# A change to a kernel

A Trainium2 kernel in Tile. Each change is traced through the code before it is run; then its result is given, and at the end why.

## The inputs

From the reference program:

~~~python
D_MODEL = 1024
BATCH = 1
SEQ = 1024
DEPTH = 1
GLA_HEADS = 4
GLA_DK = 64
GLA_DV = 128
GLA_GATE_RANK = 16
GLA_GATE_TEMP = 16.0
GLA_CHUNK = 64
SWA_HEADS = 8
SWA_KV_HEADS = 2
SWA_HEAD_DIM = 64
SWA_WINDOW = 128
SWA_BLOCK = 128
PEER_HEADS = 8
PEER_N_KEYS = 128
PEER_N_EXPERTS = PEER_N_KEYS * PEER_N_KEYS
PEER_QUERY_DIM = 256
PEER_TOPK = 16
PEER_TOKEN_BLOCK = 128
RMS_EPS = 1e-6
GLA_QK_WIDTH = GLA_HEADS * GLA_DK
GLA_WIDTH = GLA_HEADS * GLA_DV
SWA_WIDTH = SWA_HEADS * SWA_HEAD_DIM
SWA_KV_WIDTH = SWA_KV_HEADS * SWA_HEAD_DIM
MIX_WIDTH = GLA_WIDTH + SWA_WIDTH
IN_WIDTH = 2 * GLA_QK_WIDTH + GLA_WIDTH + GLA_GATE_RANK + GLA_WIDTH + SWA_WIDTH + 2 * SWA_KV_WIDTH
kernel_name = "hymba_gla_swa_peer_adaln"
_drawn_inputs = setup_inputs
def setup_inputs(seed: int = 0) -> dict:
    key = jax.random.key(seed)
    ks = jax.random.split(key, 24)
    f32 = jnp.float32
    n = lambda k, shape, sc: (jax.random.normal(k, shape, f32) * sc)
    gain = lambda k, shape: 1.0 + 0.02 * jax.random.normal(k, shape, f32)
    half = PEER_QUERY_DIM // 2
    return {
        "x": n(ks[0], (BATCH, SEQ, D_MODEL), 1.0),
        "c": n(ks[1], (BATCH, D_MODEL), 1.0),
        "w_ada": n(ks[2], (DEPTH, D_MODEL, 6 * D_MODEL), 0.5 * D_MODEL ** -0.5),
        "b_ada": n(ks[3], (DEPTH, 6 * D_MODEL), 0.02),
        "norm1_g": gain(ks[4], (DEPTH, D_MODEL)),
        "norm2_g": gain(ks[5], (DEPTH, D_MODEL)),
        "w_in": n(ks[6], (DEPTH, D_MODEL, IN_WIDTH), D_MODEL ** -0.5),
        "w_gla_alpha": n(ks[7], (DEPTH, GLA_GATE_RANK, GLA_QK_WIDTH), GLA_GATE_RANK ** -0.5),
        "b_gla_alpha": n(ks[8], (DEPTH, GLA_QK_WIDTH), 0.1),
        "gla_norm_g": gain(ks[9], (DEPTH, GLA_WIDTH)),
        "swa_sinks": n(ks[10], (DEPTH, SWA_HEADS), 0.5),
        "swa_norm_g": gain(ks[11], (DEPTH, SWA_WIDTH)),
        "w_out": n(ks[12], (DEPTH, MIX_WIDTH, D_MODEL), MIX_WIDTH ** -0.5),
        "w_peer_q": n(ks[13], (DEPTH, D_MODEL, PEER_HEADS * PEER_QUERY_DIM), D_MODEL ** -0.5),
        "peer_keys_1": n(ks[14], (DEPTH, PEER_N_KEYS, half), half ** -0.5),
        "peer_keys_2": n(ks[15], (DEPTH, PEER_N_KEYS, half), half ** -0.5),
        "peer_u": n(ks[16], (DEPTH, PEER_N_EXPERTS, D_MODEL), D_MODEL ** -0.5),
        "peer_v": n(ks[17], (DEPTH, PEER_N_EXPERTS, D_MODEL), 0.2),
        "final_g": gain(ks[18], (D_MODEL,)),
    }
def setup_inputs(seed=0):
    import zlib
    import numpy as np
    out = dict(_drawn_inputs(seed))
    spreads = {}
    factors = {'norm1_g': 7.195,
     'norm2_g': 64.0,
     'b_gla_alpha': 8.0,
     'gla_norm_g': 22.964,
     'swa_sinks': 200.0,
     'swa_norm_g': 64.0,
     'final_g': 26.028}
    for name, (base, spread) in spreads.items():
        noise = np.random.default_rng([zlib.crc32(name.encode()), seed]).standard_normal(out[name].shape)
        drawn = base * np.exp(spread * noise) if base else spread * noise
        out[name] = __import__('jax').numpy.asarray(drawn.astype(out[name].dtype))
    for name, factor in factors.items():
        out[name] = (out[name] * factor).astype(out[name].dtype)
    return out
~~~

## The kernel

This version passes the check below. Lines that stand in the diff are not repeated here, as marked.

~~~python
from contextlib import ExitStack
import concourse.bass as bass
import concourse.tile as tile
from concourse import mybir
from concourse._compat import with_exitstack
from concourse.masks import make_identity
F = mybir.dt.float32
R = mybir.dt.float32r
U32 = mybir.dt.uint32
U8 = mybir.dt.uint8
BF = mybir.dt.bfloat16
AF = mybir.ActivationFunctionType
AL = mybir.AluOpType
PSUM = bass.MemoryType.PSUM
DRAM = bass.MemoryType.DRAM
X = mybir.AxisListType.X
S = 1024
D = 1024
NB = S // 128
GT = 512
GB = GT // 128
NG = S // GT
LEVELS = (64, 32, 16, 8, 4, 2, 1)
NL = len(LEVELS) + 1
PAIRS = (0, 4, 1, 5, 2, 6, 3, 7)
LOW = -3.0e38
def bc(ap, shape):
# ... lines 28 to 46 stand in the diff
    V.memset(mhalf, -0.5)
    x1d = [dp.tile([128, D], F, name=f"x1d{b}", tag=f"x1d{b}") for b in range(NB)]
    h2d = [dp.tile([8, 128, GT], F, name=f"h2d{g}", tag=f"h2d{g}") for g in range(NG)]
    badaT = cst("badaT", [128, 48])
    SP.dma_start(badaT, b_adaT)
    g1c = cst("g1c", [128, 8])
    SP.dma_start(g1c, g1T)
    g2c = cst("g2c", [128, 8])
    SP.dma_start(g2c, g2T)
    baT = cst("baT", [128, 2])
    SP.dma_start(baT, b_alphaT)
    gcat = cst("gcat", [128, 8])
    SP.dma_start(gcat, gcatT)
    sink = cst("sink", [128, 8])
    SP.dma_start(sink, sinks[0:1, :].to_broadcast([128, 8]))
    walpha = cst("walpha", [16, 256])
    SP.dma_start(walpha, w_alpha)
# ... lines 64 to 70 stand in the diff
            t = w4t("wada")
            SP.dma_start(t, w_adaT[j])
            V.tensor_tensor_reduce(out=t, in0=t, in1=cact, scale=1.0, scalar=badaT[:, j:j + 1], op0=AL.mult, op1=AL.add,
                                   accum_out=modT[:, j:j + 1])
    def row_of(dst, part):
        rep = w4t("rep", [128, 8, 128])
        V.tensor_copy(rep, bc(modT[:, part * 8:part * 8 + 8].unsqueeze(2), [128, 8, 128]))
        for half in range(2):
            p = pst("row")
# ... lines 80 to 102 stand in the diff
        return w4.tile(list(shape), dt, name=name, tag="w4")
    def rstd_of(src, n, name):
        junk = w4t("junk")
        ss = sm.tile([128, 1], F, name=name + "s", tag="ss", bufs=6)
        A.activation(junk[:, :n], src, AF.Square, accum_out=ss)
        v = sm.tile([128, 1], F, name=name + "v", tag="sv", bufs=6)
        V.tensor_scalar(out=v, in0=ss, scalar1=1.0 / n, scalar2=1e-6, op0=AL.mult, op1=AL.add)
        r = sm.tile([128, 1], F, name=name + "r", tag="sr", bufs=6)
        GP.tensor_tensor(r, v, mhalf[:, 0:1], AL.pow)
        return r
    def split_w(src, kn, width, tag="w"):
        hl = wp.tile([128, 2, kn, width], R, name="whl", tag="whl", bufs=3)
        A.activation(hl[:, 0], src, AF.Copy)
        V.tensor_tensor(hl[:, 1], src, hl[:, 0], AL.subtract)
        return hl
    def load_chunk(w, ci):
        res = []
        for hk in range(2):
            raw = wp.tile([128, 4, 256], F, name="wraw", tag="wraw", bufs=2)
            SP.dma_start(raw, w[ci, hk])
            res.append(split_w(raw, 4, 256))
        return res
    def mm3(p, lh, rh, first, last):
        PE.matmul(p, lhsT=lh[0], rhs=rh[0], start=first, stop=False)
        PE.matmul(p, lhsT=lh[0], rhs=rh[1], start=False, stop=False)
        PE.matmul(p, lhsT=lh[1], rhs=rh[0], start=False, stop=last)
    def proj_T(ch, hT, mt, evac):
        p = pst("pT")
        for k in range(8):
            w = ch[k // 4]
            cs = slice(mt * 128, mt * 128 + 128)
            mm3(p, (w[:, 0, k % 4, cs], w[:, 1, k % 4, cs]), (hT[:, 0, k], hT[:, 1, k]), k == 0, k == 7)
        evac(p)
    def proj_tok(ch, hT, b, evac):
        p = pst("pK")
        for k in range(8):
            w = ch[k // 4]
            ts = slice(b * 128, b * 128 + 128)
            mm3(p[:, :256], (hT[:, 0, k, ts], hT[:, 1, k, ts]), (w[:, 0, k % 4], w[:, 1, k % 4]), k == 0, k == 7)
        evac(p[:, :256])
    def transpose_split(blocks, hT, k, mul, add=None, spill=None):
        p = pst("tr")
        for i, a in enumerate(blocks):
            PE.transpose(p[:, i * 128:(i + 1) * 128], a, ident)
        t = w2.tile([128, GT], F, name="trt", tag="w2")
        if add is None:
            V.tensor_scalar(out=t, in0=p, scalar1=mul, scalar2=None, op0=AL.mult)
        else:
            V.tensor_scalar(out=t, in0=p, scalar1=mul, scalar2=add, op0=AL.mult, op1=AL.add)
        A.activation(hT[:, 0, k], t, AF.Copy)
        V.tensor_tensor(hT[:, 1, k], t, hT[:, 0, k], AL.subtract)
        if spill is not None:
            SP.dma_start(spill, t)
    def prelude(g):
        t0 = g * GT
        xn = []
        for b in range(GB):
            xt = w4t("xt")
            SP.dma_start(xt, x[t0 + b * 128:t0 + b * 128 + 128, :])
            r = rstd_of(xt, D, "n1")
            V.tensor_scalar(out=xt, in0=xt, scalar1=r, scalar2=None, op0=AL.mult)
            xn.append(xt)
        if g == 0:
            cact = w4t("cact")
            SP.dma_start(cact, c[0:1, :].to_broadcast([128, D]))
            A.activation(cact, cact, AF.Silu)
# ... lines 169 to 175 stand in the diff
        kg = w4t("kg", [128, 2, GT])
        ks2 = hp.tile([128, 128 + GT], F, name="ks2", tag="ks2", bufs=2)
        vs2 = hp.tile([128, 1 + GB, 128], F, name="vs2", tag="vs2", bufs=2)
        if g:
            V.tensor_copy(ks2[:, :128], prev[0][:, GT:])
            V.tensor_copy(vs2[:, 0], prev[1][:, GB])
        prev[:] = [ks2, vs2]
        alr = hp.tile([16, GT], F, name="alr", tag="alr")
        for ci in (0, 1, 4):
            ch = load_chunk(w_in, ci)
            for mt in range(2):
                if ci == 0:
                    proj_T(ch, hT, mt, lambda p, mt=mt: A.activation(qg[:, mt], p, AF.Copy, scale=0.125))
                elif ci == 1:
# ... lines 190 to 197 stand in the diff
        for i in range(2):
            p = pst("z")
            PE.matmul(p, lhsT=walpha[:, i * 128:(i + 1) * 128], rhs=alr, start=True, stop=True)
            zm = w2.tile([128, GT], F, name="zm", tag="w2")
            V.tensor_scalar(out=zm, in0=p, scalar1=baT[:, i:i + 1], scalar2=0.0, op0=AL.add, op1=AL.min)
            za = w2.tile([128, GT], F, name="za", tag="w2")
            A.activation(za, p, AF.Abs, bias=baT[:, i:i + 1])
# ... lines 205 to 211 stand in the diff
            for mt in range(2):
# ... lines 213 to 224 stand in the diff
        if g == 0:
            mod_part(cact, 2)
            mod_part(cact, 3)
# ... lines 228 to 234 stand in the diff
        ST = [w4t(f"ST{i}", [128, GB, 2, 128]) for i in range(2)]
        for i in range(2):
            V.memset(ST[i], 0.0)
        qf, kf, bf = (t.rearrange("p i t -> p (i t)") for t in (qg, kg, bcum))
        for li in range(NL):
            if li < len(LEVELS):
                m = LEVELS[li]
                e = w4t("e")
                ev, bv, qv, kv = (t.rearrange("p (s u) -> p s u", u=2 * m) for t in (e, bf, qf, kf))
                n = 2 * GT // (2 * m)
                ref = bc(bv[:, :, m - 1:m], [128, n, m])
                V.tensor_tensor(ev[:, :, m:], bv[:, :, m:], ref, AL.subtract)
                V.tensor_tensor(ev[:, :, :m], ref, bv[:, :, :m], AL.subtract)
                A.activation(e, e, AF.Exp, scale=1.0 / 16)
                V.tensor_tensor(ev[:, :, m:], ev[:, :, m:], qv[:, :, m:], AL.mult)
                V.tensor_tensor(ev[:, :, :m], ev[:, :, :m], kv[:, :, :m], AL.mult)
                ek = eq = e.rearrange("p (i t) -> p i t", i=2)
            else:
                ek, eq = kg, qg
            for bp in range(GB // 2):
                pp = [pst(f"lv{i}") for i in range(2)]
                for b in (2 * bp, 2 * bp + 1):
                    cols = slice(b * 128, b * 128 + 128)
                    for h in range(4):
                        rows = slice((h % 2) * 64, (h % 2) * 64 + 64)
# ... lines 260 to 266 stand in the diff
        blast = bcum.rearrange("p i (b t) -> p (i b) t", t=128)[:, :, 127:128]
        dec = sm.tile([128, 2 * GB], F, name="dec", tag="dec")
        A.activation(dec.unsqueeze(2), blast, AF.Exp, scale=1.0 / 16)
        V.tensor_tensor(eb, eb, qf, AL.mult)
        kb = w4t("kb")
        V.tensor_tensor(kb.rearrange("p (b t) -> p b t", t=128), bc(blast, [128, 2 * GB, 128]),
                        bf.rearrange("p (b t) -> p b t", t=128), AL.subtract)
        A.activation(kb, kb, AF.Exp, scale=1.0 / 16)
        V.tensor_tensor(kb, kb, kf, AL.mult)
        eb = eb.rearrange("p (i t) -> p i t", i=2)
        kb = kb.rearrange("p (i t) -> p i t", i=2)
        for b in range(GB):
            cols = slice(b * 128, b * 128 + 128)
            po2 = [pst(f"po{i}") for i in range(2)]
            pos = [po2[h % 2][:, (h // 2) * 128:(h // 2) * 128 + 128] for h in range(4)]
            for h in range(4):
# ... lines 283 to 289 stand in the diff
            kt = w2.tile([128, 256], F, name="kt", tag="w2")
            A.activation(kt, pk[:, :256], AF.Copy)
            pu = pst("pu")
            for h in range(4):
# ... lines 294 to 300 stand in the diff
            for h in range(4):
                A.activation(junk[:, h * 128:(h + 1) * 128], pos[h], AF.Square, accum_out=ss[:, h:h + 1])
            V.tensor_scalar(out=ss, in0=ss, scalar1=1.0 / 128, scalar2=1e-6, op0=AL.mult, op1=AL.add)
            rr = sm.tile([128, 4], F, name="grr", tag="grr")
            GP.tensor_tensor(rr, ss, mhalf, AL.pow)
            for h in range(4):
                hc = slice(h * 128, h * 128 + 128)
                gt = rg[b // 2][:, b % 2, hc]
                V.scalar_tensor_tensor(out=gt, in0=pos[h], scalar=rr[:, h:h + 1], in1=gt, op0=AL.mult, op1=AL.mult)
        cs_ = [w4t(f"cs{i}", [128, 2, 512]) for i in range(2)]
        for b in range(GB):
            blk = g * GB + b
            cols = slice(b * 128, b * 128 + 128)
            k0 = 128 if blk == 0 else 0
            W = 256 - k0
            po = pst("so")
            mx = sm.tile([128, 8], F, name="mx", tag="mx")
            sume = sm.tile([128, 8], F, name="sume", tag="sume")
            for hb in range(2):
                sc = w4t("sc", [128, 4, 256])
                pp = [pst(f"sp{v}") for v in range(2)]
                for u in range(2):
                    for v in range(2):
                        rows = slice(v * 64, v * 64 + 64)
                        PE.matmul(pp[v][:, u * 256:u * 256 + W], lhsT=qs[hb][rows, u, cols],
                                  rhs=ks2[rows, b * 128 + k0:b * 128 + 256], start=True, stop=True)
# ... lines 327 to 333 stand in the diff
                V.tensor_scalar(out=nm, in0=mx[:, hs], scalar1=-1.0, scalar2=None, op0=AL.mult)
                for u in range(4):
                    A.activation(sc[:, u, :W], sc[:, u, :W], AF.Exp, bias=nm[:, u:u + 1], accum_out=sume[:, hb * 4 + u:hb * 4 + u + 1])
                nk = W // 128
                pT = w4t("pT", [128, 8, 128])
                for u2 in range(2):
                    pp = pst("pp")
                    for u in range(2):
                        for kk_ in range(nk):
                            o = (u * nk + kk_) * 128
                            PE.transpose(pp[:, o:o + 128], sc[:, u2 * 2 + u, kk_ * 128:(kk_ + 1) * 128], ident)
                    A.activation(pT[:, u2 * 4:u2 * 4 + 2 * nk], pp[:, :256 * nk].rearrange("p (a t) -> p a t", t=128), AF.Copy)
                for u in range(4):
                    h = PAIRS[hb * 4 + u]
                    for kk_ in range(nk):
                        kvc = (h // 4) * 64
                        PE.matmul(po[:, h * 64:h * 64 + 64], lhsT=pT[:, (u // 2) * 4 + (u % 2) * nk + kk_],
                                  rhs=vs2[:, b + 2 - nk + kk_, kvc:kvc + 64], start=kk_ == 0, stop=kk_ == nk - 1)
            es = sm.tile([128, 8], F, name="es", tag="es")
            V.tensor_tensor(es, sink, mx, AL.subtract)
            A.activation(es, es, AF.Exp)
            V.tensor_tensor(es, es, sume, AL.add)
            V.reciprocal(es, es)
            ow = w2.tile([128, 512], F, name="ow", tag="w2")
            V.tensor_tensor(ow.rearrange("p (k j d) -> p j k d", k=2, j=4), po.rearrange("p (k j d) -> p j k d", k=2, j=4),
# ... lines 359 to 365 stand in the diff
            transpose_split([src[b // 2][:, b % 2, kc] for b in range(GB)], cT_, k, gcat[:, k:k + 1])
        ys = [w4t(f"y{b}") for b in range(GB)]
        for ci in range(4):
# ... lines 369 to 375 stand in the diff
            SP.dma_start(xt, x[blk * 128:blk * 128 + 128, :])
            V.tensor_tensor(xt, xt, ys[b], AL.add)
# ... lines 378 to 390 stand in the diff
            for mt in range(2):
                proj_T(ch, h2T, mt, lambda p, mt=mt: A.activation(qT[:, mt], p, AF.Copy))
# ... lines 393 to 454 stand in the diff
        h2 = gp.tile([128, 8, 128], F, name="h2l", tag="g")
        GP.dma_start(h2, h2d[g][:, :, b * 128:b * 128 + 128].rearrange("k p t -> p k t"))
        h2p = pg.tile([128, D], F, name="h2p", tag="h2p")
        for k in range(8):
            PE.transpose(h2p[:, k * 128:(k + 1) * 128], h2[:, k], ident)
        a = sm.tile([128, 128], F, name="acts", tag="acts")
        for j in range(128):
            u = gp.tile([128, D], F, name="u", tag="g")
            GP.indirect_dma_start(out=u, out_offset=None, in_=peer_u, in_offset=bass.IndirectOffsetOnAxis(ap=exi[:, j:j + 1], axis=0))
            V.tensor_tensor_reduce(out=u, in0=u, in1=h2p, scale=1.0, scalar=0.0, op0=AL.mult, op1=AL.add, accum_out=a[:, j:j + 1])
# ... lines 465 to 471 stand in the diff
        po = pg.tile([128, D], F, name="peer", tag="peer")
        for r in range(4):
# ... lines 474 to 515 stand in the diff
    f32 = np.float32
    cols = lambda v: np.ascontiguousarray(v.reshape(-1, 128).T)
    wa = w_ada[0]
    w_adaT = np.ascontiguousarray(wa.T).reshape(48, 128, D)
    wi = w_in[0]
    o = np.cumsum([0, 256, 256, 512, 16, 512, 512, 128, 128])
# ... lines 522 to 528 stand in the diff
    bias = np.where(((dist >= 0) & (dist < 128))[None], -slopes[:, None, None] * dist, -1e30)[list(PAIRS)]
    i = np.arange(128)
    lvl = np.zeros((128, NL, 128), f32)
    for n, m in enumerate(LEVELS):
        lvl[:, n] = (i[:, None] // (2 * m) == i[None] // (2 * m)) & (i[:, None] % (2 * m) < m) & (i[None] % (2 * m) >= m)
    lvl[:, NL - 1] = np.eye(128)
    return dict(
# ... lines 536 to 543 stand in the diff
    from concourse.bass_utils import run_bass_kernel_spmd
    ins = layout(**{k: np.asarray(v) for k, v in inputs.items()})
    nc = bacc.Bacc("TRN2", target_bir_lowering=False, num_devices=1)
    arrays, args = {}, []
    for name in _INS:
        a = np.ascontiguousarray(ins[name])
# ... lines 550 to 556 stand in the diff
~~~

## The check

Each version is built for the chip and then run in the instruction-level simulator with its race detector on. The run must end, and the outputs must be finite and agree with the reference within bounds. A version can fail by a data race, a semaphore race, a deadlock, NaN or inf, wrong values, a read of memory that it has not written, or a refusal by the build. The simulator fills memory that was never written with NaN and refuses most reads of bytes that still belong to an earlier tile. Tile gives a tile its slot at its first write; tiles of one tag take their slots in the order in which the code first writes them, while other ready work may be reordered; a deadlock over slots is found when the kernel is built. The race detector takes semaphore waits and drains, with what follows from them, as order. Queue order serves between TensorE's matmuls and transposes, except in the row-tile case below; on another engine it does not order a compute instruction's write after an earlier compute instruction's read, whatever the distance. It also counts as data races, when nothing orders them, two engines on one PSUM bank and 32-partition quadrant, reads included; two matmuls from different row tiles of one tiling mode into one bank and quadrant; and two Pool instructions in which different Q7 cores both read or both write the same 16 partitions, the cores being counted from each operand's start partition. A wait on an engine's compute instruction covers its earlier compute instructions. Most reads of SBUF or PSUM bytes last written under another tensor's name are refused, padding included.

## Change 1, to the kernel above

~~~diff
--- before.py
+++ after.py
@@ -28,19 +28,20 @@
     return ap.to_broadcast(list(shape))
 @with_exitstack
 def hymba_peer_kernel(ctx, tc, x, c, w_adaT, b_adaT, g1T, g2T, w_in, w_alpha, b_alphaT,
-                      gcatT, sinks, w_out, w_q, keysT, peer_u, peer_v, final_g, c_bias, c_lvl, c_iota, out):
+                      gcatT, sinks, w_out, w_q, keysT, peer_u, peer_uT, peer_v, final_g, c_bias, c_lvl, c_iota, c_low, out):
     nc = tc.nc
     V, A, PE, SP, GP = nc.vector, nc.scalar, nc.tensor, nc.sync, nc.gpsimd
     cp = ctx.enter_context(tc.tile_pool(name="cp", bufs=1))
     dp = ctx.enter_context(tc.tile_pool(name="dp", bufs=1, space=DRAM))
     gp = ctx.enter_context(tc.tile_pool(name="gp", bufs=6))
+    hx = ctx.enter_context(tc.tile_pool(name="hx", bufs=1))
     sm = ctx.enter_context(tc.tile_pool(name="sm", bufs=2))
-    ps = ctx.enter_context(tc.tile_pool(name="ps", bufs=3, space=PSUM))
     pg = ctx.enter_context(tc.tile_pool(name="pg", bufs=1, space=PSUM))
     def cst(name, shape, dt=F):
         return cp.tile(shape, dt, name=name, tag=name)
     def pst(name):
-        return ps.tile([128, 512], F, name=name, tag="ps")
+        return ps_pool[0].tile([128, 512], F, name=name, tag="ps")
+    ps_pool = [None]
     ident = cst("ident", [128, 128])
     make_identity(nc, ident)
     mhalf = cst("mhalf", [128, 4])
@@ -64,7 +65,6 @@
     modT = cst("modT", [128, 48])
     A1 = cst("A1", [128, 8])
     A2 = cst("A2", [128, 8])
-    gate1 = cst("gate1", [128, D])
     gate2d = dp.tile([128, D], F, name="gate2d", tag="gate2d")
     def mod_part(cact, part):
         for j in range(part * 8, part * 8 + 8):
@@ -80,23 +80,26 @@
             for j in range(4):
                 PE.matmul(p[:, j * 128:(j + 1) * 128], lhsT=rep[:, half * 4 + j], rhs=ident, start=True, stop=True)
             A.activation(dst[:, half * 512:half * 512 + 512], p, AF.Copy)
-    kk = cst("kk", [128, 2, 128])
-    bias = cst("bias", [128, 8, 256], BF)
-    lvl = cst("lvl", [128, NL, 128], U8)
-    iota = cst("iota", [128, 16])
-    reset = cst("reset", [128, GT])
-    state = cst("state", [128, 2, 128])
+    iota = cst("iota", [128, 128])
+    c31 = cst("c31", [128, 4], U32)
+    lows = cst("lows", [128, 16])
     wz = [cst(f"wz{i}", [128, 32 * 32 + 32]) for i in range(2)]
+    K = {}
     def late_consts():
+        for name, shape, dt in (("kk", [128, 2, 128], F), ("bias", [128, 8, 256], BF), ("lvl", [128, NL, 128], U8), ("reset", [128, GT], F),
+                                ("state", [128, 2, 128], F), ("gate1", [128, D], F)):
+            K[name] = hp.tile(shape, dt, name=name, tag=name)
         t = w4t("lvlf", [128, NL, 128])
         SP.dma_start(t, c_lvl)
-        V.tensor_copy(lvl, t)
-        GP.dma_start(bias, c_bias)
-        SP.dma_start(kk, keysT)
-        SP.dma_start(iota, c_iota[0:1, :].to_broadcast([128, 16]))
-        V.memset(reset, 1.0)
-        V.memset(reset.rearrange("p (b t) -> p b t", t=128)[:, :, 0:1], 0.0)
-        V.memset(state, 0.0)
+        V.tensor_copy(K["lvl"], t)
+        GP.dma_start(K["bias"], c_bias)
+        SP.dma_start(K["kk"], keysT)
+        SP.dma_start(iota, c_iota[0:1, :].to_broadcast([128, 128]))
+        SP.dma_start(lows, c_low[0:1, :].to_broadcast([128, 16]))
+        V.memset(c31, 31)
+        V.memset(K["reset"], 1.0)
+        V.memset(K["reset"].rearrange("p (b t) -> p b t", t=128)[:, :, 0:1], 0.0)
+        V.memset(K["state"], 0.0)
         for t in wz:
             V.memset(t, 0.0)
     def w4t(name, shape=(128, D), dt=F):
@@ -169,7 +172,7 @@
             mod_part(cact, 1)
             mod_part(cact, 0)
             V.scalar_tensor_tensor(out=A1, in0=modT[:, 8:16], scalar=1.0, in1=g1c, op0=AL.add, op1=AL.mult)
-        hT = hp.tile([128, 2, 8, GT], R, name="hT", tag="hT")
+        hT = hx.tile([128, 2, 8, GT], R, name="hT", tag="hT")
         for k in range(8):
             transpose_split([xn[b][:, k * 128:(k + 1) * 128] for b in range(GB)], hT, k, A1[:, k:k + 1], modT[:, k:k + 1])
         qg = w4t("qg", [128, 2, GT])
@@ -190,8 +193,17 @@
                     proj_T(ch, hT, mt, lambda p, mt=mt: A.activation(kg[:, mt], p, AF.Copy))
                 elif mt == 0:
                     proj_T(ch, hT, mt, lambda p: A.activation(ks2[:, 128:], p, AF.Copy))
-                else:
-                    proj_T(ch, hT, mt, lambda p: V.tensor_copy(alr, p[0:16, :]))
+        ch = load_chunk(w_in, 5)
+        pa = w2.tile([128, GB, 16], F, name="pa", tag="pa", bufs=1)
+        for b in range(GB):
+            def ev(p):
+                A.activation(vs2[:, 1 + b], p[:, :128], AF.Copy)
+                V.tensor_copy(pa[:, b], p[:, 128:144])
+            proj_tok(ch, hT, b, ev)
+        p = pst("pa")
+        for b in range(GB):
+            PE.transpose(p[0:16, b * 128:(b + 1) * 128], pa[:, b], ident)
+        A.activation(alr, p[0:16, :], AF.Copy)
         if g == 0:
             late_consts()
         bcum = w4t("bcum", [128, 2, GT])
@@ -205,7 +217,7 @@
             A.activation(za, za, AF.Exp, scale=-1.0)
             A.activation(za, za, AF.Ln, bias=1.0)
             V.tensor_tensor(zm, zm, za, AL.subtract)
-            V.tensor_tensor_scan(bcum[:, i], reset, zm, 0.0, AL.mult, AL.add)
+            V.tensor_tensor_scan(bcum[:, i], K["reset"], zm, 0.0, AL.mult, AL.add)
         qs = [w4t(f"qs{i}", [128, 2, GT]) for i in range(2)]
         for ci in (2, 3):
             ch = load_chunk(w_in, ci)
@@ -213,12 +225,10 @@
                 proj_T(ch, hT, mt, lambda p, mt=mt: A.activation(qs[ci - 2][:, mt], p, AF.Copy, scale=0.125))
         vg = [w4t(f"vg{i}", [128, 2, 512]) for i in range(2)]
         rg = [w4t(f"rg{i}", [128, 2, 512]) for i in range(2)]
-        for ci in (5, 6, 7, 8, 9):
+        for ci in (6, 7, 8, 9):
             ch = load_chunk(w_in, ci)
             for b in range(GB):
-                if ci == 5:
-                    proj_tok(ch, hT, b, lambda p, b=b: A.activation(vs2[:, 1 + b], p[:, :128], AF.Copy))
-                elif ci < 8:
+                if ci < 8:
                     proj_tok(ch, hT, b, lambda p, b=b: A.activation(vg[b // 2][:, b % 2, (ci - 6) * 256:(ci - 5) * 256], p, AF.Copy))
                 else:
                     proj_tok(ch, hT, b, lambda p, b=b: A.activation(rg[b // 2][:, b % 2, (ci - 8) * 256:(ci - 7) * 256], p, AF.Silu))
@@ -228,7 +238,7 @@
             mod_part(cact, 4)
             mod_part(cact, 5)
             V.scalar_tensor_tensor(out=A2, in0=modT[:, 32:40], scalar=1.0, in1=g2c, op0=AL.add, op1=AL.mult)
-            row_of(gate1, 2)
+            row_of(K["gate1"], 2)
             t = w4t("g2row")
             row_of(t, 5)
             SP.dma_start(gate2d, t)
@@ -260,7 +270,7 @@
                         o = (b % 2 * 2 + h // 2) * 128
                         PE.matmul(pp[h % 2][:, o:o + 128], lhsT=ek[rows, h // 2, cols], rhs=eq[rows, h // 2, cols], start=True, stop=True)
                 for i in range(2):
-                    V.copy_predicated(ST[i][:, 2 * bp:2 * bp + 2].rearrange("p b h t -> p (b h) t"), bc(lvl[:, li:li + 1, :], [128, 4, 128]),
+                    V.copy_predicated(ST[i][:, 2 * bp:2 * bp + 2].rearrange("p b h t -> p (b h) t"), bc(K["lvl"][:, li:li + 1, :], [128, 4, 128]),
                                       pp[i].rearrange("p (a t) -> p a t", t=128))
         eb = w4t("eb")
         A.activation(eb, bf, AF.Exp, scale=1.0 / 16)
@@ -283,7 +293,7 @@
                 rows = slice((h % 2) * 64, (h % 2) * 64 + 64)
                 hc = slice(h * 128, h * 128 + 128)
                 PE.matmul(pos[h], lhsT=ST[h % 2][:, b, h // 2], rhs=vg[b // 2][:, b % 2, hc], start=True, stop=False)
-                PE.matmul(pos[h], lhsT=eb[rows, h // 2, cols], rhs=state[rows, h // 2], start=False, stop=True)
+                PE.matmul(pos[h], lhsT=eb[rows, h // 2, cols], rhs=K["state"][rows, h // 2], start=False, stop=True)
             pk = pst("pk")
             for i in range(2):
                 PE.transpose(pk[:, i * 128:(i + 1) * 128], kb[:, i, cols], ident)
@@ -294,7 +304,7 @@
                 PE.matmul(pu[(h % 2) * 64:(h % 2) * 64 + 64, (h // 2) * 128:(h // 2) * 128 + 128], lhsT=kt[:, h * 64:h * 64 + 64],
                           rhs=vg[b // 2][:, b % 2, h * 128:h * 128 + 128], start=True, stop=True)
             for i in range(2):
-                V.scalar_tensor_tensor(out=state[:, i], in0=state[:, i], scalar=dec[:, i * GB + b:i * GB + b + 1],
+                V.scalar_tensor_tensor(out=K["state"][:, i], in0=K["state"][:, i], scalar=dec[:, i * GB + b:i * GB + b + 1],
                                        in1=pu[:, i * 128:(i + 1) * 128], op0=AL.mult, op1=AL.add)
             junk = w2.tile([128, 512], F, name="gj", tag="w2")
             ss = sm.tile([128, 4], F, name="gss", tag="gss")
@@ -327,7 +337,7 @@
                 for u in range(2):
                     for v in range(2):
                         h = hb * 4 + u * 2 + v
-                        V.tensor_tensor_reduce(out=sc[:, u * 2 + v, :W], in0=pp[v][:, u * 256:u * 256 + W], in1=bias[:, h, k0:], scale=1.0,
+                        V.tensor_tensor_reduce(out=sc[:, u * 2 + v, :W], in0=pp[v][:, u * 256:u * 256 + W], in1=K["bias"][:, h, k0:], scale=1.0,
                                                scalar=sink[:, h:h + 1], op0=AL.add, op1=AL.max, accum_out=mx[:, h:h + 1])
                 hs = slice(hb * 4, hb * 4 + 4)
                 nm = sm.tile([128, 4], F, name="nm", tag="nm")
@@ -359,7 +369,7 @@
                             bc(es.rearrange("p (j k) -> p j k", k=2).unsqueeze(3), [128, 4, 2, 64]), AL.mult)
             r = rstd_of(ow, 512, "sw")
             V.tensor_scalar(out=cs_[b // 2][:, b % 2], in0=ow, scalar1=r, scalar2=None, op0=AL.mult)
-        cT_ = hp.tile([128, 2, 8, GT], R, name="cT", tag="hT")
+        cT_ = hx.tile([128, 2, 8, GT], R, name="cT", tag="hT")
         for k in range(8):
             src = rg if k < 4 else cs_
             kc = slice(k % 4 * 128, k % 4 * 128 + 128)
@@ -369,7 +379,7 @@
             ch = load_chunk(w_out, ci)
             cs = slice(ci * 256, ci * 256 + 256)
             for b in range(GB):
-                proj_tok(ch, cT_, b, lambda p, b=b: V.tensor_tensor(ys[b][:, cs], p, gate1[:, cs], AL.mult))
+                proj_tok(ch, cT_, b, lambda p, b=b: V.tensor_tensor(ys[b][:, cs], p, K["gate1"][:, cs], AL.mult))
         for b in range(GB):
             blk = g * GB + b
             xt = w4t("xr")
@@ -378,13 +388,10 @@
             SP.dma_start(x1d[blk], xt)
             r = rstd_of(xt, D, "n2")
             V.tensor_scalar(out=ys[b], in0=xt, scalar1=r, scalar2=None, op0=AL.mult)
-        h2T = hp.tile([128, 2, 8, GT], R, name="h2T", tag="hT")
+        h2T = hx.tile([128, 2, 8, GT], R, name="h2T", tag="hT")
         for k in range(8):
             transpose_split([ys[b][:, k * 128:(k + 1) * 128] for b in range(GB)], h2T, k, A2[:, k:k + 1], modT[:, 24 + k:25 + k], h2d[g][k])
-        vt = w4t("vals", [128, GB, 8, 2, 16])
-        it = w4t("idxs", [128, GB, 8, 2, 16], U32)
-        vals = [vt[:, b] for b in range(GB)]
-        idxs = [it[:, b] for b in range(GB)]
+        sels = [sel_begin(b) for b in range(GB)]
         for hd in range(8):
             ch = load_chunk(w_q, hd)
             qT = w4t("qT", [128, 2, GT])
@@ -393,62 +400,85 @@
             for b in range(GB):
                 p = pst("sk")
                 for a in range(2):
-                    PE.matmul(p[:, a * 128:(a + 1) * 128], lhsT=qT[:, a, b * 128:(b + 1) * 128], rhs=kk[:, a], start=True, stop=True)
+                    PE.matmul(p[:, a * 128:(a + 1) * 128], lhsT=qT[:, a, b * 128:(b + 1) * 128], rhs=K["kk"][:, a], start=True, stop=True)
                 s = w2.tile([128, 2, 128], F, name="s", tag="w2")
                 A.activation(s, p[:, :256].rearrange("p (a n) -> p a n", a=2), AF.Copy)
-                for a in range(2):
-                    top16(s[:, a], vals[b][:, hd, a], idxs[b][:, hd, a], 128)
-        return vals, idxs
+                sel_head(sels[b], hd, s)
+        return h2T, sels
     def top16(s, v, i, n):
         V.max(out=v[:, 0:8], in_=s)
         V.max_index(i[:, 0:8], v[:, 0:8], s)
         V.match_replace(out=s, in_to_replace=v[:, 0:8], in_values=s, imm_value=LOW)
         V.max(out=v[:, 8:16], in_=s)
         V.max_index(i[:, 8:16], v[:, 8:16], s)
-    def select(vals, idxs):
-        ci = sm.tile([128, 8, 16], U32, name="ci", tag="ci")
-        sc = sm.tile([128, 8, 16], F, name="tsc", tag="tsc")
-        for hb in range(2):
-            cand = w4t("cand", [128, 4, 16, 16])
-            hs = slice(hb * 4, hb * 4 + 4)
-            V.tensor_tensor(cand, bc(vals[:, hs, 0].unsqueeze(3), [128, 4, 16, 16]), bc(vals[:, hs, 1].unsqueeze(2), [128, 4, 16, 16]), AL.add)
-            for h in range(4):
-                top16(cand[:, h].rearrange("p a b -> p (a b)"), sc[:, hb * 4 + h], ci[:, hb * 4 + h], 256)
-        idf = sm.tile([128, 8, 2, 16], F, name="idf", tag="idf")
-        V.tensor_copy(idf, idxs)
-        half = sm.tile([128, 8, 16], U32, name="half", tag="half")
-        halff = sm.tile([128, 8, 16], F, name="halff", tag="halff")
-        ee = [sm.tile([128, 8, 16], F, name=f"e{a}", tag=f"e{a}") for a in range(2)]
+    ROWS = ((0, 1, 16, 0), (1, 1, 16, 16), (2, 2, 8, 32), (4, 4, 4, 48), (8, 8, 2, 64))
+    def sel_begin(b):
+        t = {}
+        for n, shape, dt in (("sc", [128, 8, 16], F), ("e0", [128, 8, 16], F), ("e1", [128, 8, 16], F), ("ix", [128, 4, 2, 16], U32), ("ci", [128, 4, 16], U32)):
+            t[n] = w2.tile(shape, dt, name=f"{n}_{b}", tag=f"{n}_{b}", bufs=1)
+        return t
+    def sel_head(t, hd, s):
+        h4 = hd % 4
+        v = w2.tile([128, 2, 16], F, name="tv", tag="tv")
         for a in range(2):
-            if a == 0:
-                V.tensor_scalar(out=half, in0=ci, scalar1=4, scalar2=None, op0=AL.logical_shift_right)
-            else:
-                V.tensor_scalar(out=half, in0=ci, scalar1=15, scalar2=None, op0=AL.bitwise_and)
-            V.tensor_copy(halff, half)
-            for hb in range(2):
-                hs = slice(hb * 4, hb * 4 + 4)
-                oh = w4t("oh", [128, 4, 16, 16])
-                V.tensor_tensor(oh, bc(halff[:, hs].unsqueeze(3), [128, 4, 16, 16]),
-                                bc(iota.unsqueeze(1).unsqueeze(1), [128, 4, 16, 16]), AL.is_equal)
-                V.tensor_tensor(oh, oh, bc(idf[:, hs, a].unsqueeze(2), [128, 4, 16, 16]), AL.mult)
-                V.tensor_reduce(out=ee[a][:, hs], in_=oh, axis=X, op=AL.add)
-        ex = sm.tile([128, 128], F, name="ex", tag="ex")
-        V.scalar_tensor_tensor(out=ex, in0=ee[0].rearrange("p h s -> p (h s)"), scalar=128.0, in1=ee[1].rearrange("p h s -> p (h s)"),
+            top16(s[:, a], v[:, a], t["ix"][:, h4, a], 128)
+        cand = w2.tile([128, 80], F, name="cand", tag="cand")
+        for i0, ni, nj, off in ROWS:
+            V.tensor_tensor(cand[:, off:off + ni * nj].rearrange("p (i j) -> p i j", j=nj), bc(v[:, 0, i0:i0 + ni].unsqueeze(2), [128, ni, nj]),
+                            bc(v[:, 1, :nj].unsqueeze(1), [128, ni, nj]), AL.add)
+        top16(cand, t["sc"][:, hd], t["ci"][:, h4], 80)
+        if h4 == 3:
+            sel_decode(t, hd - 3)
+    def sel_decode(t, h0):
+        hs = slice(h0, h0 + 4)
+        idf = w2.tile([128, 4, 2, 16], F, name="idf", tag="idf", bufs=1)
+        V.tensor_copy(idf, t["ix"])
+        pos = w2.tile([128, 4, 16], F, name="pos", tag="pos", bufs=1)
+        V.tensor_copy(pos, t["ci"])
+        col = w2.tile([128, 4, 16], U32, name="col", tag="col", bufs=1)
+        V.tensor_scalar(out=col, in0=t["ci"], scalar1=4, scalar2=None, op0=AL.logical_shift_right)
+        V.tensor_tensor(col, bc(c31.unsqueeze(2), [128, 4, 16]), col, AL.logical_shift_right)
+        V.tensor_tensor(col, col, t["ci"], AL.bitwise_and)
+        colf = w2.tile([128, 4, 16], F, name="colf", tag="colf", bufs=1)
+        V.tensor_copy(colf, col)
+        dif = w2.tile([128, 4, 16], F, name="dif", tag="dif", bufs=1)
+        V.tensor_copy(dif[:, :, 0:1], idf[:, :, 0, 0:1])
+        V.tensor_tensor(dif[:, :, 1:], idf[:, :, 0, 1:], idf[:, :, 0, :15], AL.subtract)
+        for a in range(2):
+            src, key, op, tab = ((pos, lows, AL.is_ge, dif), (colf, iota[:, :16], AL.is_equal, idf[:, :, 1]))[a]
+            oh = w4t("oh", [128, 4, 16, 16])
+            V.tensor_tensor(oh, bc(src.unsqueeze(3), [128, 4, 16, 16]), bc(key.unsqueeze(1).unsqueeze(1), [128, 4, 16, 16]), op)
+            V.tensor_tensor(oh, oh, bc(tab.unsqueeze(2), [128, 4, 16, 16]), AL.mult)
+            V.tensor_reduce(out=t[f"e{a}"][:, hs], in_=oh, axis=X, op=AL.add)
+    def sel_gates(t, b):
+        gates = sm.tile([128, 8, 16], F, name="gates", tag="gates", bufs=GB)
+        sc = t["sc"]
+        V.tensor_tensor(gates, sc, bc(sc[:, :, 0:1], [128, 8, 16]), AL.subtract)
+        A.activation(gates, gates, AF.Exp)
+        gs = w2.tile([128, 8], F, name="gs", tag="gs")
+        V.tensor_reduce(out=gs, in_=gates, axis=X, op=AL.add)
+        V.reciprocal(gs, gs)
+        V.tensor_tensor(gates, gates, bc(gs.unsqueeze(2), [128, 8, 16]), AL.mult)
+        return gates.rearrange("p h s -> p (h s)")
+    def sel_gather(t, b):
+        ex = w2.tile([128, 128], F, name="ex", tag="ex")
+        V.scalar_tensor_tensor(out=ex, in0=t["e0"].rearrange("p h s -> p (h s)"), scalar=128.0, in1=t["e1"].rearrange("p h s -> p (h s)"),
                                op0=AL.mult, op1=AL.add)
-        exi = sm.tile([128, 128], U32, name="exi", tag="exi", bufs=GB + 1)
+        exi = sm.tile([128, 128], U32, name="exi", tag="exi", bufs=GB)
         V.tensor_copy(exi, ex)
         p = pst("ext")
         PE.transpose(p[:, :128], ex, ident)
-        exT = sm.tile([128, 128], U32, name="exT", tag="exT", bufs=GB + 1)
+        exT = sm.tile([128, 128], U32, name="exT", tag="exT", bufs=GB)
         V.tensor_copy(exT, p[:, :128])
-        gates = sm.tile([128, 8, 16], F, name="gates", tag="gates", bufs=GB + 1)
-        V.tensor_tensor(gates, sc, bc(sc[:, :, 0:1], [128, 8, 16]), AL.subtract)
-        A.activation(gates, gates, AF.Exp)
-        gs = sm.tile([128, 8], F, name="gs", tag="gs")
-        V.tensor_reduce(out=gs, in_=gates, axis=X, op=AL.add)
-        V.reciprocal(gs, gs)
-        V.tensor_tensor(gates, gates, bc(gs.unsqueeze(2), [128, 8, 16]), AL.mult)
-        return exi, exT, gates.rearrange("p h s -> p (h s)")
+        return exi, exT, sel_gates(t, b)
+    def sel_dense(t, b, lists):
+        gates = sel_gates(t, b)
+        p = pst("dl")
+        for n, a in enumerate((t["e0"].rearrange("p h s -> p (h s)"), t["e1"].rearrange("p h s -> p (h s)"), gates)):
+            PE.transpose(p[:, n * 128:(n + 1) * 128], a, ident)
+        A.activation(lists[:, 0, b], p[:, :128], AF.Copy)
+        A.activation(lists[:, 1, b], p[:, 128:256], AF.Copy, scale=-1.0)
+        A.activation(lists[:, 2, b], p[:, 256:384], AF.Copy)
     def gather_block(blk, sel):
         exi, exT, gates = sel
         g, b = divmod(blk, GB)
@@ -465,7 +495,7 @@
         w = sm.tile([128, 128], F, name="wts", tag="wts")
         A.activation(w, a, AF.Gelu)
         V.tensor_tensor(w, w, gates, AL.mult)
-        p = pg.tile([128, 512], F, name="wT", tag="wT")
+        p = pg.tile([128, D], F, name="wT", tag="h2p")
         PE.transpose(p[:, :128], w, ident)
         wT = sm.tile([128, 4, 4, 8], F, name="wTs", tag="wTs")
         A.activation(wT, p[:, :128].rearrange("p (q r t) -> p r q t", q=4, r=4), AF.Copy)
@@ -474,42 +504,116 @@
             w = wz[r % 2]
             V.tensor_copy(w[:, 31:31 + 1024].rearrange("p (q t z) -> p q t z", q=4, t=8)[:, :, :, 0], wT[:, r])
             for t in range(8):
+                vv = []
                 for q in range(4):
                     v = gp.tile([128, D], F, name="v", tag="g")
                     tok = q * 32 + r * 8 + t
-                    lo = 31 + (q * 8 + t) * 32 - (r * 8 + t)
                     GP.indirect_dma_start(out=v, out_offset=None, in_=peer_v, in_offset=bass.IndirectOffsetOnAxis(ap=exT[:, tok:tok + 1], axis=0))
-                    for hf in range(2):
-                        PE.matmul(po[q * 32:q * 32 + 32, hf * 512:hf * 512 + 512], lhsT=w[:, lo:lo + 32], rhs=v[:, hf * 512:hf * 512 + 512],
+                    vv.append(v)
+                for hf in range(2):
+                    for q in range(4):
+                        lo = 31 + (q * 8 + t) * 32 - (r * 8 + t)
+                        PE.matmul(po[q * 32:q * 32 + 32, hf * 512:hf * 512 + 512], lhsT=w[:, lo:lo + 32], rhs=vv[q][:, hf * 512:hf * 512 + 512],
                                   start=r + t == 0, stop=r == 3 and t == 7, skip_group_check=True)
-        x1 = gp.tile([128, D], F, name="x1l", tag="g")
-        GP.dma_start(x1, x1d[blk])
-        y = gp.tile([128, D], F, name="yl", tag="g")
-        GP.dma_start(y, gate2d)
+        finish(po, blk, gp, GP)
+    def finish(po, blk, pool, dma):
+        x1 = pool.tile([128, D], F, name="x1l", tag="g")
+        dma.dma_start(x1, x1d[blk])
+        y = pool.tile([128, D], F, name="yl", tag="g")
+        dma.dma_start(y, gate2d)
         V.tensor_tensor(y, po, y, AL.mult)
         V.tensor_tensor(x1, x1, y, AL.add)
         ss = sm.tile([128, 1], F, name="fs", tag="fss")
         A.activation(y, x1, AF.Square, accum_out=ss)
-        v_ = sm.tile([128, 1], F, name="fv", tag="fsv")
-        V.tensor_scalar(out=v_, in0=ss, scalar1=1.0 / D, scalar2=1e-6, op0=AL.mult, op1=AL.add)
+        v = sm.tile([128, 1], F, name="fv", tag="fsv")
+        V.tensor_scalar(out=v, in0=ss, scalar1=1.0 / D, scalar2=1e-6, op0=AL.mult, op1=AL.add)
         r = sm.tile([128, 1], F, name="fr", tag="fsr")
-        GP.tensor_tensor(r, v_, mhalf[:, 0:1], AL.pow)
-        GP.dma_start(y, final_g[0:1, :].to_broadcast([128, D]))
+        GP.tensor_tensor(r, v, mhalf[:, 0:1], AL.pow)
+        dma.dma_start(y, final_g[0:1, :].to_broadcast([128, D]))
         V.scalar_tensor_tensor(out=x1, in0=x1, scalar=r, in1=y, op0=AL.mult, op1=AL.mult)
-        GP.dma_start(out[blk * 128:blk * 128 + 128, :], x1)
+        dma.dma_start(out[blk * 128:blk * 128 + 128, :], x1)
+    def build_gates(lists):
+        for b in range(GB):
+            st = gt.tile([128, 128, 128], F, name="st", tag="st", bufs=1)
+            for t4 in range(32):
+                p = pst("gt")
+                for t in range(t4 * 4, t4 * 4 + 4):
+                    o1 = gt.tile([128, 128], F, name="o1", tag="o1", bufs=6)
+                    V.tensor_scalar(out=o1, in0=iota, scalar1=lists[:, 0, b, t:t + 1], scalar2=lists[:, 2, b, t:t + 1], op0=AL.is_equal, op1=AL.mult)
+                    o2 = gt.tile([128, 128], F, name="o2", tag="o2", bufs=6)
+                    A.activation(o2, iota, AF.Abs, bias=lists[:, 1, b, t:t + 1])
+                    A.activation(o2, o2, AF.Relu, bias=1.0, scale=-1.0)
+                    PE.matmul(p[:, (t % 4) * 128:(t % 4) * 128 + 128], lhsT=o2, rhs=o1, start=True, stop=True)
+                A.activation(st[:, :, t4 * 4:t4 * 4 + 4], p.rearrange("p (t i) -> p i t", t=4), AF.Copy)
+            for q in range(4):
+                SP.dma_start(gd[q * 32:q * 32 + 32, :, b * 128:b * 128 + 128].rearrange("i p t -> p i t"), st[:, q * 32:q * 32 + 32])
+    def dense_u(i, h2T):
+        u = du.tile([128, 8, 128], F, name="ur", tag="ur")
+        SP.dma_start(u, peer_uT[i])
+        hl = du.tile([128, 2, 8, 128], R, name="uh", tag="uh")
+        A.activation(hl[:, 0], u, AF.Copy)
+        V.tensor_tensor(hl[:, 1], u, hl[:, 0], AL.subtract)
+        p = pst("da")
+        for k in range(8):
+            mm3(p, (hl[:, 0, k], hl[:, 1, k]), (h2T[:, 0, k], h2T[:, 1, k]), k == 0, k == 7)
+        ga = du.tile([128, GT], F, name="ga", tag="ga", bufs=4)
+        A.activation(ga, p, AF.Gelu)
+        return ga
+    def dense_w(i, ga):
+        g = dv.tile([128, GT], F, name="gl", tag="gl", bufs=3)
+        SP.dma_start(g, gd[i])
+        V.tensor_tensor(g, g, ga, AL.mult)
+        wl = dv.tile([128, 2, GT], R, name="wl", tag="wl", bufs=VG + 1)
+        A.activation(wl[:, 0], g, AF.Copy)
+        V.tensor_tensor(wl[:, 1], g, wl[:, 0], AL.subtract)
+        v = dv.tile([128, D], F, name="vr", tag="vr", bufs=2)
+        SP.dma_start(v, peer_v[i * 128:i * 128 + 128, :])
+        vl = dv.tile([128, 2, D], R, name="vl", tag="vl", bufs=VG + 1)
+        A.activation(vl[:, 0], v, AF.Copy)
+        V.tensor_tensor(vl[:, 1], v, vl[:, 0], AL.subtract)
+        return wl, vl
+    def dense_v(ws, acc, first):
+        for b in range(GB):
+            ts = slice(b * 128, b * 128 + 128)
+            for hf in range(2):
+                ds = slice(hf * 512, hf * 512 + 512)
+                p = pst("dv")
+                for n, (wl, vl) in enumerate(ws):
+                    mm3(p, (wl[:, 0, ts], wl[:, 1, ts]), (vl[:, 0, ds], vl[:, 1, ds]), n == 0, n == len(ws) - 1)
+                if first:
+                    A.activation(acc[:, b, ds], p, AF.Copy)
+                else:
+                    V.tensor_tensor(acc[:, b, ds], p, acc[:, b, ds], AL.add)
+    VG = 4
+    gd = dp.tile([128, 128, GT], F, name="gd", tag="gd")
+    prev = []
+    lists = sm.tile([128, 3, GB, 128], F, name="lists", tag="lists", bufs=1)
     with ExitStack() as pre:
+        ps_pool[0] = pre.enter_context(tc.tile_pool(name="ps", bufs=4, space=PSUM))
         wp = pre.enter_context(tc.tile_pool(name="wp", bufs=2))
         hp = pre.enter_context(tc.tile_pool(name="hp", bufs=1))
-        w4 = pre.enter_context(tc.tile_pool(name="w4", bufs=13))
+        w4 = pre.enter_context(tc.tile_pool(name="w4", bufs=11))
         w2 = pre.enter_context(tc.tile_pool(name="w2", bufs=4))
-        prev = []
-        for g in range(NG):
-            vals, idxs = prelude(g)
-            sels = [select(vals[b], idxs[b]) for b in range(GB)]
-            for b in range(GB):
-                gather_block(g * GB + b, sels[b])
+        h2T, sels = prelude(0)
+        sels = [sel_gather(sels[b], b) for b in range(GB)]
+        for b in range(GB):
+            gather_block(b, sels[b])
+        h2T, sels = prelude(1)
+        for b in range(GB):
+            sel_dense(sels[b], b, lists)
+    ps_pool[0] = ctx.enter_context(tc.tile_pool(name="pd", bufs=4, space=PSUM))
+    du = ctx.enter_context(tc.tile_pool(name="du", bufs=2))
+    with tc.tile_pool(name="gt", bufs=1) as gt:
+        build_gates(lists)
+    dv = ctx.enter_context(tc.tile_pool(name="dv", bufs=1))
+    acc = dv.tile([128, GB, D], F, name="acc", tag="acc")
+    for grp in range(128 // VG):
+        ws = [dense_w(i, dense_u(i, h2T)) for i in range(grp * VG, grp * VG + VG)]
+        dense_v(ws, acc, grp == 0)
+    for b in range(GB):
+        finish(acc[:, b], GB + b, gp, SP)
 _INS = ['x', 'c', 'w_adaT', 'b_adaT', 'g1T', 'g2T', 'w_in', 'w_alpha', 'b_alphaT', 'gcatT', 'sinks',
-        'w_out', 'w_q', 'keysT', 'peer_u', 'peer_v', 'final_g', 'c_bias', 'c_lvl', 'c_iota']
+        'w_out', 'w_q', 'keysT', 'peer_u', 'peer_uT', 'peer_v', 'final_g', 'c_bias', 'c_lvl', 'c_iota', 'c_low']
 def layout(x, c, w_ada, b_ada, norm1_g, norm2_g, w_in, w_gla_alpha, b_gla_alpha, gla_norm_g, swa_sinks, swa_norm_g, w_out,
            w_peer_q, peer_keys_1, peer_keys_2, peer_u, peer_v, final_g):
     import numpy as np
@@ -522,7 +626,7 @@
     sec = [wi[:, o[i]:o[i + 1]] for i in range(8)]
     q_s = sec[5].reshape(D, 8, 64)[:, list(PAIRS)].reshape(D, 512)
     z = lambda n: np.zeros((D, n), f32)
-    wcat = np.concatenate([sec[0], sec[1], q_s, sec[6], sec[3], z(112), sec[7], z(128), sec[2], sec[4]], axis=1)
+    wcat = np.concatenate([sec[0], sec[1], q_s, sec[6], z(128), sec[7], sec[3], z(112), sec[2], sec[4]], axis=1)
     chunks = lambda w: np.ascontiguousarray(w.reshape(2, 4, 128, -1, 256).transpose(3, 0, 2, 1, 4))
     slopes = 2.0 ** -(np.arange(8) + 1.0)
     dist = np.arange(128)[:, None] + 128 - np.arange(256)[None]
@@ -536,8 +640,9 @@
         x=x[0], c=c, w_adaT=w_adaT, b_adaT=cols(b_ada[0]), g1T=cols(norm1_g[0]), g2T=cols(norm2_g[0]),
         w_in=chunks(wcat), w_alpha=w_gla_alpha[0], b_alphaT=cols(b_gla_alpha[0]),
         gcatT=cols(np.concatenate([gla_norm_g[0], swa_norm_g[0]])), sinks=swa_sinks[:, list(PAIRS)], w_out=chunks(w_out[0]), w_q=chunks(w_peer_q[0]),
-        keysT=np.stack([peer_keys_1[0].T, peer_keys_2[0].T], axis=1), peer_u=peer_u[0], peer_v=peer_v[0], final_g=final_g[None],
-        c_bias=bias.transpose(1, 0, 2).astype(f32), c_lvl=lvl, c_iota=np.arange(16, dtype=f32)[None])
+        keysT=np.stack([peer_keys_1[0].T, peer_keys_2[0].T], axis=1), peer_u=peer_u[0], peer_uT=np.ascontiguousarray(peer_u[0].reshape(128, 128, 8, 128).transpose(0, 3, 2, 1)), peer_v=peer_v[0], final_g=final_g[None],
+        c_bias=bias.transpose(1, 0, 2).astype(f32), c_lvl=lvl, c_iota=np.arange(128, dtype=f32)[None],
+        c_low=np.array([[0, 16, 32, 40, 48, 52, 56, 60, 64, 66, 68, 70, 72, 74, 76, 78]], f32))
 def kernel(**inputs):
     import numpy as np
     import concourse.bacc as bacc
@@ -550,7 +655,7 @@
         arrays[f"in_{name}_dram"] = a
         args.append(nc.dram_tensor(f"in_{name}_dram", a.shape, mybir.dt.from_np(a.dtype), kind="ExternalInput").ap())
     args.append(nc.dram_tensor("out_dram", (S, D), F, kind="ExternalOutput").ap())
-    with tile.TileContext(nc) as tc:
+    with tile.TileContext(nc, schedule_with_timeline_sim=True) as tc:
         hymba_peer_kernel(tc, *args)
     r = run_bass_kernel_spmd(nc, [arrays], core_ids=[0])
     return r.results[0]["out_dram"][None]
~~~

### Trace

1. The hunks, in order.
- Signature: adds `peer_uT` and `c_low`. Pool `hx` (bufs=1) is new. `ps` becomes `ps_pool[0]`.
- Constants: `gate1`, `kk`, `bias`, `lvl`, `reset`, `state` move to `hp` under dict `K`. `iota` widens to 128; `c31` and `lows` are new.
- hT, cT and h2T move to `hx`, still one tag with one slot.
- Chunk 5 now carries the v columns and the alpha columns. `pa` is [128,4,16], transposed to `alr`.
- reset, lvl, state, bias, gate1 and kk uses go through `K`.
- vals and idxs become tiles in `w2`, `tv` in each `sel_head` call and `ix` per block. `select` becomes `sel_head`, `sel_decode`, `sel_gates`, `sel_gather` and `sel_dense`.
- gather_block: wT moves to tag `h2p`, the v loop holds four tiles, and the tail becomes `finish`.
- New for group 1: `build_gates`, `dense_u`, `dense_w`, `dense_v`.
- Pools: `ps` has 4 banks and `w4` goes from 13 to 11. `pd`, `du`, `gt` and `dv` open later.
- layout: wcat reordered, `peer_uT` and `c_low` added; TileContext gets a scheduling flag.

2. PSUM. `h2p` is 4096 B, two banks, and now also holds wT; `peer` has two banks; `ps` has four. The sum is 8, the count the Trainium skill gives. `pd` follows `ps` after `pre` closes, again 8. wT needs h2p released, and h2p's last reader is the reduce at j=127, which w waits for through `a`. That wait ends.

3. Projection columns. In the new wcat, chunk 4 is sec[6] plus 128 zeros, and only mt=0 is evacuated at `ks2[:, 128:]`. Chunk 5 is sec[7] (128), sec[3] (16), z(112). `p[:, :128]` is v and `p[:, 128:144]` is alpha. `ev` closes over `b`, but proj_tok calls it within the same trip, so b is right. Four transposes of [128,16] fill `p[0:16, 0:512]`, and `alr` is [16,512]. The values match.

4. Candidates. ROWS sizes are 16+16+16+16+16=80. Row starts are 0, 16, then 32, 40, then 48..60 by 4, then 64..78 by 2, equal to `c_low`. Column mask: pos>>4 is 0..4, and 31 shifted by that gives 31, 15, 7, 3, 1. For pos 17, 15&17=1; for pos 41, 7&41=1; for pos 31, 15&31=15; for pos 79, 1&79=1. For pos 0..15, 31&pos=pos. `dif` summed over starts ≤ pos telescopes to idf[i]. All correct.

5. Space within `pre`, in bytes with 32 B rounding.
- cp: ident 512, small tiles 32+192+160, walpha 1024, modT 192, A1/A2 64, iota 512, c31 32, lows 64, wz 8448. Sum 11232.
- gp 24576, hx 32768.
- sm: ss/sv/sr 576, seven small tags 448, gates/exi/exT 6144, acts/wts/wTs 3072, fss/fsv/fsr 192, lists 6144. Sum 16576.
- wp: 8192+24576=32768.
- hp: K tiles 13312, ks2 5120, vs2 5120, alr 2048. Sum 25600.
- w4: 11×4096=45056.
- w2: 8192+256+9216+512+1280+512+1024+128+2048=23168.
The total is 211744, against about 212,800. It fits by about 1,100 bytes. Two more w4 slots would not have fitted.

6. Does every moment of `prelude` live within 11 w4 slots? Each w4t call goes to tag `w4`, with no override of bufs. The count for g=0 follows.
- Norm: xn 4, cact 1, wada in rotation. Under 11.
- After transpose_split the xn tiles go free. Then qg, kg, bcum, qs0, qs1, vg0, vg1, rg0, rg1 are nine, and cact makes ten.
- mod_part(cact, 4): wada makes eleven. It just fits.
- row_of(t, 5): cact is done; nine plus g2row plus rep is eleven. It fits.

7. Then come `ST = [w4t(f"ST{i}", ...)]` and `V.memset(ST[i], 0.0)`. Nine plus two is eleven, all slots held. The next tile is `e = w4t("e")` at li=0, m=64, first written by `V.tensor_tensor(ev[:, :, m:], bv[:, :, m:], ref, AL.subtract)`. It is the twelfth. Can any of the eleven be freed first?
- qg and kg: `ev ... qv` and `kv` read them at this level, and li=7 uses `ek, eq = kg, qg`. Held.
- bcum: read by the very instruction that needs the slot. Held.
- ST0 and ST1: copy_predicated writes them from matmuls of `e`, and `lhsT=ST[h % 2][:, b, h // 2]` reads them later. Held.
- vg: read by `rhs=vg[b // 2]...` in the matmuls next to ST and in the pu matmul. The pos matmuls read vg together with ST, after all eight levels. Held.
- rg: `gt = rg[b // 2]` is scaled from pos after that. Held.
- qs0 and qs1: read at `lhsT=qs[hb][rows, u, cols]`, in the window attention.

8. Could the scheduler run the window attention early and free qs? Its scores need a `sc` tile of tag w4, and qs is read by matmuls into `sp`, not by a w4 write. Those matmuls alone could run ahead, but 2 halves × 4 blocks use two PSUM tiles each, 16 in all, and `ps` has four. To release them, the reduce must write `sc`, whose first write comes after e's in code order for this tag. `sc` therefore cannot take a slot before `e`. qs[0] is read at hb=0 for b=0..3, so its last reader is block 3, behind three blocks of evacuations into `sc`. Held as well.

9. So `e` waits for a slot whose release depends on `e`. The old bufs=13 agrees with this count: at `kb` the live set was nine, ST twice, eb and kb, thirteen exactly. `vals` and `idxs` moved to w2, but they were allocated after h2T, far from this peak, so their removal saves nothing here. The moved constants were never in w4.

10. Remaining places, briefly. peer_uT is [i, p, k, j]; `u` is [p, k, j] and the product [j, t]. gates give [j, i] per token, stored as gd[i, j, t], matching dense_w. In gather_block each bank and quadrant gets its first matmul with start at r=t=0, and four `v` tiles fit in six slots. The late pools total 85152+32768+92160=210080 bytes, which fits; with gt it is 189600.

11. Weighing. Arithmetic, layout and space close. The slot cycle on tag `w4` in the first `prelude` is met on every schedule, since twelve tiles are needed at once and eleven exist. The build's slot allocation should report it before any simulation. The forecast is a deadlock at the first write of `e`.

Verdict before the run: it deadlocks (chance of passing: 4 in 100).

### Result

The version deadlocked.

~~~text
DeadlockException: Deadlock detected!
Tile wraw_2396 (needed by I-2397, InstDMACopy from kernel.py::125) is waiting for a slot of tag 'wraw' (without tag= or offset=, a tile's tag is its name) of pool 'wp' (bufs=2); all of that tag's slots are held by wraw_2282, wraw_2391.
Tile whl_2284 (needed by I-2285, InstActivation from kernel.py::118) is waiting for a slot of tag 'whl' (without tag= or offset=, a tile's tag is its name) of pool 'wp' (bufs=3); all of that tag's slots are held by whl_2165, whl_2170, whl_2279.
Tile e_1341 (needed by I-1342, InstTensorTensor from kernel.py::256) is waiting for a slot of tag 'w4' of pool 'w4' (bufs=11); all of that tag's slots are held by ST0_1337, ST1_1338, bcum_603, kg_295, qg_294, qs0_624, qs1_625, rg0_752, rg1_753, vg0_750, vg1_751.
If the tiles on a line above must be live at the same time, raise bufs= for their tag or give some of them another tag.
  line 658, in kernel: with tile.TileContext(nc, schedule_with_timeline_sim=True) as tc:
~~~

## Trying a fix

Steps 7 to 9 found it: `e_1341` needs a twelfth slot of tag `w4` with bufs=11, held as listed through `ST0_1337` and `ST1_1338`. A repair must cover step 9's peak of thirteen without 8192 more bytes; hx's `hT` slot is idle between projections and `cT_`.

~~~diff
--- before.py
+++ after.py
@@ -243,5 +243,6 @@
             row_of(t, 5)
             SP.dma_start(gate2d, t)
-        ST = [w4t(f"ST{i}", [128, GB, 2, 128]) for i in range(2)]
+        STb = hx.tile([128, 2, GB, 2, 128], F, name="STb", tag="hT")
+        ST = [STb[:, i] for i in range(2)]
         for i in range(2):
             V.memset(ST[i], 0.0)
~~~

At `e` the nine projection tiles leave two slots; at `kb` nine, `eb` and `kb` make exactly eleven. `STb` takes 8192 bytes inside the existing 32768-byte slot, so the total stays 211744. It waits for the last reader of `hT` and is released by the `pos` matmuls before `cT_` is written, without a cycle. The exact fit and the dense half of group 1 are the remaining risks. Chance of passing: 77 in 100.

The patched version passed the check.

The pass confirms that eleven `w4` slots serve once `ST0` and `ST1` leave the tag, and that the dense half holds under the check; the patched version was not run on a chip. The patch cures the fault for the check. It gives up an overlap: the `ST` memsets wait for the last reader of `hT`. `cT_` waited for the `pos` matmuls already, since its transposes read the `rg` tiles, which are scaled from `pos` by way of `ss` and `rr`.

The fix text takes over a count from step 9 that is one too high. `qg` is last read by `V.tensor_tensor(eb, eb, qf, AL.mult)`, which comes before the first write of `kb` and does not need it, so `kb` can take the slot of `qg`. The tiles needed at once at `kb` are twelve before the patch, not thirteen, and ten after it, not eleven. The exact fit of eleven is where step 6 finds it, at the `mod_part` calls, `mod_part(cact, 4)` among them.

## Why change 1 failed

The rule that decides is the stated check's: a tile takes its slot at its first write, in code order within a tag. A wait is a deadlock when whatever would free a slot needs the waiting tile, or a later tile of that tag. Before the change, bufs=13 protected these lines and the peak at `kb`.

On a chip. The build stops while the instructions are being ordered, so no program exists and nothing reaches a chip.

The trace in hindsight. The forecast of the trace was right, by the right cause. Steps 7 and 8 decided it, and the result settles step 8's doubt: the scheduler did not free `qs0` and `qs1` early.

Step 8 says that the score matmuls alone could run ahead. That argument is false, though its conclusion holds. Their `sp` tiles share tag `ps` with the `lv` tiles, which come earlier in the code and are first written by matmuls that read `e`, so no `sp` tile can take a slot before `e` is written. The count of 16 tiles against four banks is not needed.

Step 9 says that the live set at `kb` was "thirteen exactly". That is false, because `qg` can be released before `kb` is first written. Twelve are needed at once there, as at `e`, and `bufs=13` left one to spare. The deadlock at `e` does not rest on that count.

The trace did not predict the waits on `wraw` and `whl`. They were consequences: the patched version passed with their pools unchanged. The conclusions of steps 3, 4 and 10 concern lines that the failing build never ran; the patched version keeps those lines and passed, which agrees with them, though no run tested any of them alone.

To carry over. When a change lowers `bufs` of a shared tag to buy space, count the tiles of that tag live at each peak, here at `e` and at `kb`, and check whether everything that would free one needs, directly or through other instructions, the waiting tile or a later tile of that tag.
